# A change to a kernel

A Trainium2 kernel in raw Bass. Each change is traced through the code before it is run; then its result is given, and at the end why.

## The inputs

From the reference program:

~~~python
D_MODEL = 1024
BATCH = 1
SEQ = 512
DEPTH = 2
DEC_BATCH = 1
DEC_SEQ = 64
PAST_LEN = 512
CHUNK = 64
N_META = 16
Q_BLOCK = 128
N_EVEN = (DEPTH + 1) // 2
N_ODD = DEPTH // 2
HG_HEADS = 4
HG_DK = 128
HG_DV = 128
HG_QK = HG_HEADS * HG_DK
HG_VO = HG_HEADS * HG_DV
FOX_HEADS = 4
FOX_DH = 128
FOX_W = FOX_HEADS * FOX_DH
FOX_FORGET_INIT = 2.0
EVEN_IN = 2 * HG_QK + 2 * HG_VO + 3 * FOX_W + FOX_HEADS
EVEN_OUT = HG_VO + FOX_W
MLA_HEADS = 8
MLA_Q_LORA = 512
MLA_KV_LORA = 256
MLA_NOPE = 128
MLA_ROPE = 64
MLA_V = 128
ODD_IN = MLA_Q_LORA + MLA_KV_LORA + MLA_ROPE
ROPE_BASE = 10000.0
N_EXPERTS = 16
N_GROUPS = 4
EXPERTS_PER_GROUP = N_EXPERTS // N_GROUPS
TOP_K = 2
D_EXPERT = 256
ALPHA = (2 * DEPTH) ** 0.25
BETA = (8 * DEPTH) ** -0.25
LN_EPS = 1e-5
RMS_EPS = 1e-6
kernel_name = 'hybrid_streaming_encoder_step'
~~~

The reference program's inputs, by name, type and shape:

~~~text
x_prompt: float32 [1, 512, 1024]
x_sample: float32 [1, 64, 1024]
state_hgrn2: float32 [1, 1, 4, 128, 128]
cache_fox_k: float32 [1, 1, 512, 4, 128]
cache_fox_v: float32 [1, 1, 512, 4, 128]
cache_fox_logf: float32 [1, 1, 512, 4]
cache_mla_ckv: float32 [1, 1, 512, 256]
cache_mla_kpe: float32 [1, 1, 512, 64]
meta_tokens: float32 [16, 1024]
even_w_in: float32 [1, 1024, 3588]
hg_lb_logits: float32 [3, 512]
hg_norm_g: float32 [1, 4, 128]
fox_forget_bias: float32 [1, 4]
even_w_out: float32 [1, 1024, 1024]
mla_w_in: float32 [1, 1024, 832]
mla_q_norm_g: float32 [1, 512]
mla_kv_norm_g: float32 [1, 256]
mla_w_uq: float32 [1, 512, 1536]
mla_w_uk: float32 [1, 256, 8, 128]
mla_w_uv: float32 [1, 256, 8, 128]
mla_w_out: float32 [1, 1024, 1024]
ln_mix_g: float32 [2, 1024]
ln_mix_b: float32 [2, 1024]
ln_ffn_g: float32 [2, 1024]
ln_ffn_b: float32 [2, 1024]
router_w: float32 [1024, 16]
router_bias: float32 [16]
moe_w_gate: float32 [2, 16, 1024, 256]
moe_w_up: float32 [2, 16, 1024, 256]
moe_w_down: float32 [2, 16, 256, 1024]
~~~

## The kernel

This version passes the check below. Parts that the changes do not touch are left out, as marked.

~~~python
from contextlib import ExitStack
import numpy as np
import concourse.bass as bass
from concourse import mybir
F32 = mybir.dt.float32
BF16 = mybir.dt.bfloat16
I32 = mybir.dt.int32
ALU = mybir.AluOpType
ACT = mybir.ActivationFunctionType
AX = mybir.AxisListType.X
D = 1024
KD = D // 128
SEQ, NS, NM, PAST = 512, 64, 16, 512
TILES = [128, 128, 128, 128, NS + NM]
NT = len(TILES)
TOK = sum(TILES)
PAD = 128 * NT
META0 = SEQ + NS
HH, FH, MH = 4, 4, 8
DH = 128
QL, KVL, NOPE, ROPE = 512, 256, 128, 64
NE, DE = 16, 256
ALPHA = 4.0 ** 0.25
LN_EPS, RMS_EPS = 1e-5, 1e-6
# ... lines 25 to 84 left out
    def __init__(self, sem, keys, step=1):
        self.sem = sem
# ... lines 87 to 92 left out
        self.eng, self.sem, self.n = eng, sem, 0
# ... lines 94 to 103 left out
def build_step(nc, const_where, consts, a, o):
# ... lines 105 to 110 left out
    with ctx:
# ... lines 112 to 115 left out
        def signal(name, keys, step=1):
            return Signal(sem(name), keys, step)
# ... lines 118 to 126 left out
        ident, reset = const("ident"), const("reset")
# ... lines 128 to 132 left out
        mixT = sb("mixT", [128, 4, TOK])
        ring = sb("ring", [128, 6 * SLOT])
        xr = sb("xr", [128, 2, D])
        rb = sb("rb", [128, 2, D])
        lng = sb("lng", [128, 2, D])
# ... lines 138 to 141 left out
        arena = sb("arena", [128, ARENA])
# ... lines 143 to 149 left out
        class Region:
            def __init__(self, start=0):
                self.n = start
            def take(self, words):
                v = arena[:, self.n:self.n + words]
                self.n += words
                assert self.n <= ARENA, self.n
                return v
# ... lines 158 to 193 left out
        probs = [r1.take(592), r1.take(592), rb[:, 0, 0:592]]
        diag = [r1.take(128), r1.take(128), rb[:, 1, 0:128]]
        pT = r1.take(2 * 640).rearrange("p (b t) -> p b t", b=2)
        r2 = Region()
        cqT = r2.take(4 * TOK).rearrange("p (k t) -> p k t", k=4)
        ckT = r2.take(2 * TOK).rearrange("p (k t) -> p k t", k=2)
        ckpT = r2.take(2 * PAST).rearrange("p (k t) -> p k t", k=2)
        peT, pepT = r2.take(KCOL), r2.take(PAST)
        qpT = r2.take(4 * TOK).rearrange("p (k t) -> p k t", k=4)
        qnT = r2.take(4 * TOK).rearrange("p (k t) -> p k t", k=4)
        knT = r2.take(4 * KCOL).rearrange("p (k t) -> p k t", k=4)
        knpT = r2.take(4 * PAST).rearrange("p (k t) -> p k t", k=4)
        r3 = Region(r2.n)
        mv_ = r2.take(9 * 512).rearrange("p (j n) -> p j n", j=9)
        assert r2.n <= ARENA - ATT
        cqb = r3.take(2 * 512).rearrange("p (b n) -> p b n", b=2)
        cvb = r3.take(2 * 256).rearrange("p (b n) -> p b n", b=2)
        kpb = r3.take(2 * 128).rearrange("p (b n) -> p b n", b=2)
        qpb = r3.take(2 * 512).rearrange("p (b n) -> p b n", b=2)
        squares = arena[:, r3.n - 2 * 512:r3.n]
        assert r3.n <= r2.n
        r3 = Region(r2.n - 4608 - 4 * PAST)
        pst = r3.take(4 * 384).rearrange("p (b n) -> p b n", b=4)
        rtmp = arena[:, ARENA - 1024:ARENA].rearrange("p (b n) -> p b n", b=4)
        r4 = Region()
        wexp = r4.take(6 * SLOT)
        xg = r4.take(2 * D).rearrange("p (b n) -> p b n", b=2)
        xgT = r4.take(2 * D).rearrange("p (b k n) -> p b k n", b=2, k=KD)
        yb = r4.take(2 * D).rearrange("p (b n) -> p b n", b=2)
        eg = r4.take(2 * 256).rearrange("p (b n) -> p b n", b=2)
        hb = r4.take(2 * 256).rearrange("p (b n) -> p b n", b=2)
        hT = r4.take(2 * 256).rearrange("p (b n) -> p b n", b=2)
        oneh = r4.take(2 * 5 * 64).bitcast(BF16).rearrange("p (b i t) -> p b i t", b=2, i=NT)
        r5 = Region()
        yg = r5.take(2 * NT * D).rearrange("p (i c n) -> p i c n", i=NT, c=2)
        wdiag = r5.take(2 * NT * 128).rearrange("p (i c t) -> p i c t", i=NT, c=2)
        adiag = r5.take(128)
        x_far = [mixT[:, :, :].rearrange("p k t -> p (k t)")[:, n * D:n * D + D] for n in range(2)]
        x_far.append(r4.take(D))
        qng = r4.take(QL + KVL)
        def residual(s, i):
            return x_far[i - 2] if s % 2 == 1 and i >= 2 else xr[:, i % 2, :]
# ... lines 236 to 242 left out
        lst = col(24).rearrange("p (b c) -> p b c", b=2)
        lmv = col(4).rearrange("p (b c) -> p b c", b=2)
        lrs = col(4).rearrange("p (b c) -> p b c", b=2)
# ... lines 246 to 254 left out
        wts = col(2 * NT).rearrange("p (c i) -> p c i", c=2)
# ... lines 256 to 270 left out
        def ticket(key, pair=None):
            if pair is None:
                pair = alt[0] % 2
                alt[0] += 1
            order[pair].append(key)
            pair_of[key] = pair
# ... lines 277 to 310 left out
        for n, (_, h, i) in enumerate(fox_units):
# ... lines 312 to 315 left out
            ticket(("PT", n), 2 + n % 2)
        IX_GROUPS = [range(e, e + 2) for e in range(0, NE, 2)]
        LAST_IX = len(IX_GROUPS) - 1
        def plan_out(l):
            for i in range(NT):
                ticket(("wo", l, i))
                ticket(("T", 2 * l, i), 2)
                ticket(("lg", l, i), 3)
            ticket(("rk", l), 0)
            for g in range(len(IX_GROUPS)):
                ticket(("ix", l, g), 3)
            if l == 1:
# ... lines 328 to 342 stand in the diff
            ticket(("pt", j), 3)
        for i in range(NT):
            ticket(("qp", i))
            ticket(("qt", i), 2)
        for g in range(2):
            for h in range(4):
                ticket(("qn", g, h))
                ticket(("kn", g, h))
                ticket(("knp", g, h))
            for j in range(9):
                ticket(("mv", g, j))
# ... lines 354 to 366 left out
        pe_full = Pairs("full")
        ps_free = Pairs("free")
        before = {}
# ... lines 370 to 372 left out
        def claim(pe, key):
            if key in before:
                pe.wait_ge(*ps_free[before[key]])
            return psum[pair_of[key]]
        def filled(eng, key):
            eng.wait_ge(*pe_full[key])
# ... lines 379 to 383 left out
                return ps_free[self.key_of(k)]
        id_in = signal("identity_loaded", ["all"], 16)
        cst_in = signal("constants_loaded", ["all"], 32)
# ... lines 387 to 395 stand in the diff
        lb_done = signal("lower_bound_logits_ready", ["max"])
        lb_e = signal("lower_bound_exps_ready", ["exp"])
        v_sb = Written(lambda i: ("v", i))
# ... lines 399 to 439 left out
        class Exps:
            def __getitem__(self, n):
                return ex_fox[n] if att_units[n][0] == "fox" else ps_free[("S", n)]
# ... lines 443 to 446 left out
        oT_ps = signal("oT_in_psum", list(range(N_ATT)))
        lnk = [(s, i) for s in range(4) for i in range(NT)]
# ... lines 449 to 455 stand in the diff
        x_st = [signal(f"rows_stored{b}", [(s, i) for s in range(4) for i in range(b, NT, 2)], 16)
                for b in range(2)]
        lng_in = signal("ln_params_loaded", list(range(4)), 32)
# ... lines 459 to 493 left out
        yg_in = [signal(f"token_rows_gathered{i}", [0, 1], 32) for i in range(NT)]
# ... lines 495 to 500 left out
        def item(name, slot, nslots, src, last):
            k, n = src.shape[1], src.shape[2]
            view = ring[:, slot * SLOT:slot * SLOT + k * n].rearrange("p (k n) -> p k n", k=k)
            items.append((name, slot, nslots, src, last, view))
        for name, c, slot, last in (("f", 1, 0, ("f", 3)), ("v", 2, 2, ("v", 4)), ("q", 0, 4, ("q", 3)),
                                    ("g", 3, 2, ("g", 4)), ("fq", 4, 2, ("fq", 3)), ("fk", 5, 0, ("fk", 4)),
                                    ("fv", 6, 4, ("fv", 4))):
            item(name, slot, 2, w_in_d[:, :, 512 * c:512 * c + 512], last)
        wo_d = [a[n][0].rearrange("(k p) n -> p k n", p=128) for n in ("even_w_out", "mla_w_out")]
        item(("wo", 0, 0), 2, 2, wo_d[0][:, :, 0:512], ("wo", 0, 4))
        item(("wo", 0, 1), 0, 2, wo_d[0][:, :, 512:1024], ("wo", 0, 4))
        n_items0 = len(items)
        item("mi0", 0, 2, mi_d[:, :, 0:512], ("mi", 4))
# ... lines 514 to 522 stand in the diff
            it = next(x for x in items if x[0] == name)
            pe.wait_ge(*w_in[it[1]][name])
            return it[5]
# ... lines 526 to 532 left out
        def token_halves(view):
            return view.rearrange("p (s t) -> p s t", s=2)[:, :, 0:TOK // 2]
# ... lines 535 to 556 left out
        def pairs(view, L):
            part = list(view.ap[0])
            both = bass.AP(view.tensor, view.offset, [part, [2 * L, 64 // L], [PAD + L, 2], [1, L]])
# ... lines 560 to 563 left out
        def _(sp):
            def load_item(n):
                name, slot, _, src, _, view = items[n]
                for last in earlier_users(n):
                    sp.wait_ge(*pe_full[last])
                sp.dma_start(view, src).then_inc(w_in[slot].sem, 16)
            def load_expert(l, e):
                gu, dn = expert_place(e)
                s = we_in[e % 4].sem
                sp.dma_start(gu[:, :, 0:DE], gate_d[l * NE + e]).then_inc(s, 16)
                sp.dma_start(gu[:, :, DE:2 * DE], up_d[l * NE + e]).then_inc(s, 16)
                sp.dma_start(dn, down_d[l * NE + e]).then_inc(s, 16)
            for i in (0, 2):
                sp.dma_start(x_in[:, i, :], a["x_prompt"][0, 128 * i:128 * i + 128, :]).then_inc(x_loaded[i].sem, 16)
            sp.dma_start(x_in[0:NS, 4, :], a["x_sample"][0]).then_inc(x_loaded[4].sem, 16)
            sp.dma_start(x_in[NS:NS + NM, 4, :], a["meta_tokens"]).then_inc(x_loaded[4].sem, 16)
            for n in range(n_items0):
                load_item(n)
            for l in range(2):
                last_att = 19 if l == 0 else N_ATT - 1
                sp.wait_ge(*oT_ps[last_att])
                if l == 0:
                    sp.wait_ge(*fv_st["all"])
                    for b in range(2):
                        sp.wait_ge(fk_st[b].sem, fk_st[b].total)
                    sp.wait_ge(*st_hg["all"])
                    sp.wait_ge(*lf_st["all"])
                else:
                    for b in range(2):
                        sp.wait_ge(mi_st[b].sem, mi_st[b].total)
                load_expert(l, 2)
                load_expert(l, 3)
                sp.wait_ge(*pe_full[("wo", l, 4)])
                load_expert(l, 0)
                load_expert(l, 1)
                for e in range(NE):
                    if e + 4 < NE:
                        sp.wait_ge(*dn_ps[(l, e)])
                        load_expert(l, e + 4)
                    sp.wait_ge(*y_sa[(l, e)])
                    sp.wait_ge(*y_sd[(l, e)])
                    sp.dma_start(y_rows[l][128 * e:128 * e + 128, :], yb[:, e % 2, :]).then_inc(y_st[e % 2].sem, 16)
# ... lines 606 to 609 left out
                sp.wait_ge(*ix_sb[(l, LAST_IX)])
                count = sp.value_load(ovi[0:1, 0:1], min_val=0, max_val=NOV)
                with sp.Fori(0, NOV) as b:
                    with sp.If(count > b):
                        sp.wait_ge(*dn_ps[(l, 14)])
                        sp.wait_ge(mk["id"], b + 1)
                        sp.sem_inc(mk["turn"], 1)
                        ex = sp.value_load(ovi[0:1, 1:2], min_val=0, max_val=NE - 1)
                        gu, dn = expert_place(2)
                        le = ex + l * NE
                        sp.dma_start(gu[:, :, 0:DE], gate_d[bass.ds(le, 1)].rearrange("o p k n -> p (o k) n")
                                     ).then_inc(mk["w"], 16)
                        sp.dma_start(gu[:, :, DE:2 * DE], up_d[bass.ds(le, 1)].rearrange("o p k n -> p (o k) n")
                                     ).then_inc(mk["w"], 16)
                        sp.dma_start(dn, down_d[bass.ds(le, 1)].rearrange("o p k n -> p (o k) n")
                                     ).then_inc(mk["w"], 16)
                        sp.wait_ge(mk["y"], b + 1)
                        sp.dma_start(y_rows[l][bass.ds(b * 128 + NE * 128, 128), :], yb[:, 0, :]
                                     ).then_inc(mk["st"], 16)
# ... lines 629 to 634 stand in the diff
                sp.wait_ge(s.sem, s.total)
        @block.gpsimd
        def _(pool):
# ... lines 638 to 641 left out
            def inverse_root(dst, src, eps, done):
                P, n = src.shape
                chain(pool.tensor_scalar(src, src, eps, None, ALU.add))
                pool.tensor_tensor(dst, src, neg_half[0:P, 0:n], ALU.pow).then_inc(done.sem, 1)
# ... lines 646 to 651 left out
            for u, (h, i) in enumerate(units):
# ... lines 653 to 655 left out
                if u >= 2:
                    pool.wait_ge(*pe_full[("A", u - 2)])
                for n, L in enumerate(LEVELS):
                    both, mid = pairs(bn[:, h % 2, 0, 128 * i:128 * i + 128], L)
# ... lines 660 to 675 left out
            pool.dma_start(vp, a["cache_fox_v"][0, 0].rearrange("(j p) h d -> p j (h d)", p=128)).then_inc(past_in.sem, 16)
            pool.dma_start(kps, a["cache_fox_k"][0, 0].rearrange("(j p) h d -> p j (h d)", p=128)).then_inc(past_in.sem, 16)
            pool.dma_start(lf[0:4, 0:PAST], a["cache_fox_logf"][0, 0].rearrange("t h -> h t"),
                           allow_slow_non_contiguous=True).then_inc(past_in.sem, 16)
# ... lines 680 to 693 left out
            pool.dma_start(fp[:, 0:NM], lf[0:4, PAST + META0:PAST + TOK], allow_slow_non_contiguous=True).then_inc(lf_st.sem, 16)
            pool.dma_start(flf_sample[0, 0].rearrange("t h -> h t"), lf[0:4, PAST + SEQ:PAST + META0],
                           allow_slow_non_contiguous=True).then_inc(lf_st.sem, 16)
            def load_residual(s, i):
                b, dst, sm = i % 2, residual(s, i), xr_in[i].sem
                if s % 2 == 1 and i >= 2:
                    pool.wait_ge(*pe_full[("wo", s // 2, 4)])
                elif i >= 2:
                    pool.wait_ge(*r_mv[(s, i - 2)])
                elif s > 0:
                    pool.wait_ge(*r_mv[(s - 1, i if s == 2 else 4 - b)])
# ... lines 705 to 709 left out
                else:
                    pool.wait_ge(*x_st[b][(s - 1, i)])
                    pool.dma_start(dst[0:TILES[i]], x_rows[s - 1][128 * i:128 * i + TILES[i], :]).then_inc(sm, 16)
            def load_ln_params(s):
                gn, bnm = (("ln_mix_g", "ln_mix_b"), ("ln_ffn_g", "ln_ffn_b"))[s % 2]
                if s > 0:
# ... lines 716 to 727 stand in the diff
                    pool.dma_start(x_rows[s][128 * i:128 * i + P, :], t[0:P, :]).then_inc(x_st[i % 2].sem, 16)
                elif i < 4:
                    pool.dma_start(y_prompt[0, 128 * i:128 * i + 128, :], t).then_inc(x_st[i % 2].sem, 16)
                else:
# ... lines 732 to 737 stand in the diff
                    load_residual(s, 0)
                    load_residual(s, 1)
                for i in range(NT):
                    layer_norm_row(s, i)
            def gather_rows(l, i):
                P = TILES[i]
                for c in range(2):
                    pool.indirect_dma_start(
                        yg[0:P, i, c, :], None, y_rows[l],
                        bass.IndirectOffsetOnAxis(ap=posi[0:P, c, i:i + 1], axis=0)).then_inc(yg_in[i].sem, 16)
            def experts(l):
                for b in range(2):
                    last = (2 * l, 4 if b == 0 else 3)
                    pool.wait_ge(*x_st[b][last])
# ... lines 752 to 767 left out
                with pool.Fori(0, NOV) as b:
                    with pool.If(count > b):
# ... lines 770 to 775 left out
                        pool.wait_ge(m["st"], b * 16 + 16)
                pool.wait_ge(*zero_st["all"])
# ... lines 778 to 781 left out
            pool.wait_ge(*zero_st["all"])
            pool.wait_ge(*g_sb[4])
            layer_norm_rows(0)
            experts(0)
# ... lines 786 to 801 stand in the diff
                store_rows(i, cvb[:, i % 2, :], ckv_prompt[0, 0], ckv_sample[0, 0], mi_st[i % 2].sem)
                store_rows(i, kpb[:, i % 2, 0:ROPE], kpe_prompt[0, 0], kpe_sample[0, 0], mi_st[i % 2].sem)
            layer_norm_rows(2)
# ... lines 805 to 807 left out
        def _(pe):
            def transpose_tile(s, i, src):
                P = TILES[i]
                ps = claim(pe, ("T", s, i))
                for k in range(KD):
                    last = pe.transpose(ps[:, 128 * k:128 * k + P], src[0:P, 128 * k:128 * k + 128], ident[0:P, 0:P])
                last.then_inc(pe_full.sem(("T", s, i)), 1)
            def to_tokens(key, i, w, n, chunks=KD, src=None, sl=None):
# ... lines 816 to 820 left out
                last.then_inc(pe_full.sem(key), 1)
            def to_features(key, w, src, ncol):
                ps = claim(pe, key)
                chunks = src.shape[1]
                n = ncol if ncol <= 512 else ncol // 2
                for s in range(ncol // n):
                    for k in range(chunks):
                        last = pe.matmul(ps[0:w.shape[2], 512 * s:512 * s + n], w[:, k, :], src[:, k, n * s:n * s + n],
                                         start=(k == 0), stop=(k == chunks - 1))
                last.then_inc(pe_full.sem(key), 1)
            pe.wait_ge(*id_in["all"])
            for i in range(NT):
                pe.wait_ge(*x_loaded[i]["all"])
                transpose_tile(-1, i, x_in[:, i, :])
            pe.wait_ge(*evac[("T", -1, 4)])
            pe.wait_ge(*evac[("T", -1, 3)])
# ... lines 837 to 841 left out
            def unit_a(u):
# ... lines 843 to 850 left out
                pe.matmul(ps[0:P, 896:896 + P], qk[:, h % 2, 0, c0:c0 + P], qk[:, h % 2, 1, c0:c0 + P],
                               start=True, stop=True).then_inc(pe_full.sem(("A", u)), 1)
            def unit_b(u):
# ... lines 854 to 858 left out
                pe.transpose(kdT_bank[0:P, :], kd[:, h % 2, c0:c0 + P], ident).then_inc(kdT_ps.sem, 1)
# ... lines 860 to 864 left out
                if i == 4:
                    pe.wait_ge(*state_in["all"])
# ... lines 867 to 880 left out
            def unit_c(u):
# ... lines 882 to 885 left out
                pe.transpose(ogT_bank[:, 0:P], og[0:P, u % 2, :], ident[0:P, 0:P]).then_inc(ogT_ps.sem, 1)
            def fk_step(i):
                to_tokens(("fk", i), i, weights(pe, "fk"), 512)
            def project(kind, n, ks):
# ... lines 890 to 897 left out
                if KD - 1 in ks:
                    last.then_inc(pe_full.sem(key), 1)
# ... lines 900 to 918 left out
            for i in range(1, NT + 1):
# ... lines 920 to 925 left out
                for h in range(4):
                    last = pe.transpose(ps[:, 128 * h:128 * h + P], fks[0:P, j % 2, 128 * h:128 * h + 128], ident[0:P, 0:P])
                last.then_inc(pe_full.sem(("fkt", j)), 1)
# ... lines 929 to 935 stand in the diff
                    last = pe.transpose(ps[:, 128 * h:128 * h + 128], kps[:, j, 128 * h:128 * h + 128], ident)
                last.then_inc(pe_full.sem(("kp", j)), 1)
            def att_scores(n):
# ... lines 939 to 944 left out
                if kind == "fox":
# ... lines 946 to 952 left out
                for lo, cols in parts:
                    if i < 4:
                        ks = [k_[:, done:done + cols] for k_ in keys]
                        first = NM + 512 - (NM + W) + done
# ... lines 957 to 965 left out
                last.then_inc(pe_full.sem(("S", n)), 1)
            def att_transpose(n):
# ... lines 968 to 977 left out
                last.then_inc(pe_full.sem(("PT", n)), 1)
# ... lines 979 to 994 left out
            def attention(first, last):
                for n in range(first, last + 3):
                    if n < last:
                        kind, h, i = att_units[n]
                        if kind == "fox" and i == 0:
                            for s in range(2):
# ... lines 1001 to 1007 left out
                                m.then_inc(pe_full.sem(("nf", h, s)), 1)
# ... lines 1009 to 1021 left out
            def out_and_experts(l):
# ... lines 1023 to 1026 left out
                for i in range(NT):
# ... lines 1028 to 1035 left out
                    last.then_inc(pe_full.sem(("wo", l, i)), 1)
# ... lines 1037 to 1052 left out
                last.then_inc(pe_full.sem(("rk", l)), 1)
# ... lines 1054 to 1057 left out
                pe.wait_ge(*ps_free[("T", 2 * l, 4)])
                experts(l)
            def slot_tokens(l, g):
# ... lines 1061 to 1066 left out
                last.then_inc(pe_full.sem(("ix", l, g)), 1)
            def combine(l, i):
                P, s = TILES[i], 2 * l + 1
                ps = claim(pe, ("cb", l, i))
                pe.wait_ge(*wd_sb[l])
                pe.wait_ge(*xr_in[i][(s, i, 0)])
                pe.wait_ge(*yg_in[i][l])
                for half in (slice(0, 512), slice(512, 1024)):
                    pe.matmul(ps[0:P, half], adiag[0:P, 0:P], residual(s, i)[0:P, half], start=True, stop=False)
                    pe.matmul(ps[0:P, half], wdiag[0:P, i, 0, 0:P], yg[0:P, i, 0, half], start=False, stop=False)
                    last = pe.matmul(ps[0:P, half], wdiag[0:P, i, 1, 0:P], yg[0:P, i, 1, half], start=False, stop=True)
                last.then_inc(pe_full.sem(("cb", l, i)), 1)
            def normed_tile(l, i):
                pe.wait_ge(*r_sb[(2 * l, i)])
                transpose_tile(2 * l, i, rb[:, i % 2, :])
            def router_logits(l, i):
                P = TILES[i]
                pe.wait_ge(*evac[("T", 2 * l, i)])
# ... lines 1085 to 1088 left out
                last.then_inc(pe_full.sem(("lg", l, i)), 1)
# ... lines 1090 to 1176 left out
            wq, wkv = weights(pe, "mi0"), weights(pe, "mi1")
            def latents_t(i):
                P = TILES[i]
                pe.wait_ge(*mi_sb[i])
                ps = claim(pe, ("mt", i))
                for k in range(4):
                    pe.transpose(ps[:, 128 * k:128 * k + P], cqb[0:P, i % 2, 128 * k:128 * k + 128], ident[0:P, 0:P])
# ... lines 1184 to 1191 stand in the diff
                transpose_tile(1, i, rb[:, i % 2, :])
                pe.wait_ge(*evac[("T", 1, i)])
                ps = claim(pe, ("mi", i))
                for w, lo, n in ((wq, 0, 512), (wkv, 512, 320)):
                    for k in range(KD):
                        last = pe.matmul(ps[0:P, lo:lo + n], xT[:, k, 128 * i:128 * i + P], w[:, k, :],
                                         start=(k == 0), stop=(k == KD - 1))
# ... lines 1199 to 1214 stand in the diff
                ps = claim(pe, ("qt", i))
                for k in range(4):
                    last = pe.transpose(ps[:, 128 * k:128 * k + P], qpb[0:P, i % 2, 128 * k:128 * k + 128], ident[0:P, 0:P])
                last.then_inc(pe_full.sem(("qt", i)), 1)
            for i in range(NT):
                P = TILES[i]
# ... lines 1221 to 1239 stand in the diff
                    ps = claim(pe, ("mv", g, j))
                    P = TILES[j] if j < 5 else 128
                    src = ckT[:, :, 128 * j:128 * j + P] if j < 5 else ckpT[:, :, 128 * (j - 5):128 * (j - 5) + 128]
                    for k in range(2):
                        last = pe.matmul(ps[0:P, 0:512], src[:, k, :], uv[:, k, 512 * g:512 * g + 512],
                                         start=(k == 0), stop=(k == 1))
                    last.then_inc(pe_full.sem(("mv", g, j)), 1)
# ... lines 1247 to 1256 left out
        def _(act):
# ... lines 1258 to 1278 left out
            act.wait_ge(*pe_full[("T", -1, 3)])
            act.dma_start(ss_, a["state_hgrn2"][0, 0].rearrange("h k v -> k h v")).then_inc(state_in.sem, 16)
            act.wait_ge(*lb_done["max"])
            act.activation(tl, tl, ACT.Exp).then_inc(lb_e.sem, 1)
            def q_copy(h):
                if h >= 2:
                    last = ("A", 5 * (h - 2) + 4)
                    act.wait_ge(*pe_full[last])
                copy(token_halves(qk[:, h % 2, 1, 0:TOK]), token_halves(filled(act, ("q", h)))).then_inc(ps_free.sem(("q", h)), 1)
            def f_exp(h):
                if h >= 1:
                    act.wait_ge(*b_sb[h - 1])
                act.activation(token_halves(ft[:, 0, 0:TOK]), token_halves(filled(act, ("f", h))), ACT.Exp, scale=-1.0).then_inc(ps_free.sem(("f", h)), 1)
            def f_log(h):
                act.wait_ge(*f_sig[h])
                act.activation(ft[:, 2, 0:TOK], ft[:, 0, 0:TOK], ACT.Ln).then_inc(f_ln.sem, 1)
            def b_steps(h):
                b = h % 2
                act.wait_ge(*b_sb[h])
                act.mul(bn[:, b, 0, :], bn[:, b, 1, :], -1.0).then_inc(nb_sb.sem, 1)
# ... lines 1299 to 1311 left out
            def unit_b(u):
# ... lines 1313 to 1321 left out
                st = hstat[0:P, 2 * b:2 * b + 1]
                act.activation(junk[0:P, 0:128], o_bank[0:P, :], ACT.Square, scale=DH ** -0.5, accum_out=st).then_inc(o_ms.sem, 1)
            def unit_c(u):
# ... lines 1325 to 1327 left out
                copy(mixT[:, h, 128 * i:128 * i + P], ogT_bank[:, 0:P]).then_inc(ogT_sb.sem, 1)
            def copy_scaled(dst, key, n, scale):
                ps = filled(act, key)
                src = ps[:, 0:n] if n <= 512 else token_halves(ps)
                act.mul(dst if n <= 512 else token_halves(dst), src, scale).then_inc(ps_free.sem(key), 1)
            def fk_copy(i):
                P, key = TILES[i], ("fk", i)
                if i == 0:
                    act.wait_ge(*st_hg["all"])
                    act.wait_ge(*og_sb[19])
                    act.wait_ge(*ogT_ps[19])
                if i >= 2:
                    act.wait_ge(*pe_full[("fkt", i - 2)])
# ... lines 1341 to 1395 left out
            def att_exp(n):
# ... lines 1397 to 1406 left out
                else:
                    act.wait_ge(*pe_full[("PT", n - 3)])
# ... lines 1409 to 1412 left out
                                              accum_out=rsum[0:P, b:b + 1]).then_inc(ps_free.sem(("S", n)), 1)
# ... lines 1414 to 1427 left out
            def out_and_experts(l):
# ... lines 1429 to 1454 left out
                count = act.value_load(ovi[0:1, 0:1], min_val=0, max_val=NOV)
                with act.Fori(0, NOV) as b:
# ... lines 1457 to 1467 stand in the diff
                    evac_tile(1, i)
                    P, b = TILES[i], i % 2
# ... lines 1470 to 1474 left out
                    act.activation(squares[0:P, 0:QL], ps[0:P, 0:QL], ACT.Square, scale=QL ** -0.5, accum_out=mst[0:P, b, 0:1])
                    act.activation(squares[0:P, QL:QL + KVL], ps[0:P, QL:QL + KVL], ACT.Square, scale=KVL ** -0.5,
# ... lines 1477 to 1495 left out
            for g in range(2):
# ... lines 1497 to 1504 left out
                if g == 0:
                    for b in range(2):
                        act.wait_ge(mi_st[b].sem, mi_st[b].total)
                    act.wait_ge(*pe_full[("qt", 4)])
# ... lines 1509 to 1514 left out
        def _(dve):
            chain = Chain(dve, c_dve)
            tt, ts, stt, copy = dve.tensor_tensor, dve.tensor_scalar, dve.scalar_tensor_tensor, dve.tensor_copy
# ... lines 1518 to 1529 left out
            dve.wait_ge(*lbl_in["all"])
            chain(dve.tensor_reduce(mx4, tl.rearrange("p j c -> p c j"), AX, ALU.max))
            tt(tl, tl, mx4.unsqueeze(1).to_broadcast([128, 3, 4]), ALU.subtract).then_inc(lb_done.sem, 1)
# ... lines 1533 to 1543 left out
            def f_steps(h):
# ... lines 1545 to 1550 left out
                if h >= 2:
                    last = ("A", 5 * (h - 2) + 4)
                    dve.wait_ge(*pe_full[last])
                chain(tt(qk[:, b, 0, 0:TOK], f2, f1, ALU.mult))
                ts(f0, f1, omlb[:, h:h + 1], lb[:, h:h + 1], ALU.mult, ALU.add).then_inc(f_sig.sem, 1)
# ... lines 1556 to 1559 left out
            def decayed(h):
# ... lines 1561 to 1564 left out
                tt(kd[:, b, 0:TOK], kd[:, b, 0:TOK], qk[:, b, 0, 0:TOK], ALU.mult).then_inc(qe_sb.sem, 1)
            def levels(u):
                h, i = units[u]
                dve.wait_ge(*de_sb[u])
                for n, L in enumerate(LEVELS):
                    both, _ = pairs(qk[:, h % 2, 0, 128 * i:128 * i + 128], L)
# ... lines 1571 to 1586 left out
            def unit_b(u):
# ... lines 1588 to 1590 left out
                if i == 4:
                    dve.wait_ge(*state_in["all"])
# ... lines 1593 to 1604 left out
            dve.wait_ge(*cst_in["all"])
# ... lines 1606 to 1614 left out
            for u in range(20):
# ... lines 1616 to 1623 left out
                if u == 19:
                    dve.wait_ge(*zero_st["all"])
                    ps = filled(dve, ("lf", 0))
                    ts(token_halves(l1[0:4, :]), token_halves(ps[0:4, :]), fb4[0:4, :], None, ALU.add).then_inc(ps_free.sem(("lf", 0)), 1)
# ... lines 1628 to 1633 left out
            dve.wait_ge(*st_hg["all"])
            dve.wait_ge(*ogT_ps[19])
            for h in range(4):
                copy(sel4[0:4, h, :], ident[0:4, h:h + 1].to_broadcast([4, 128]))
# ... lines 1638 to 1644 stand in the diff
                ff[0:4, lo:hi], ones[0:4, 0:1].to_broadcast([4, hi - lo]), lf[0:4, lo:hi], init, ALU.mult, ALU.subtract)
            scan_of(0, PAST, 0.0)
            chain(scan_of(own + META0, own + TOK, 0.0))
            scan_of(own, own + SEQ, ff[0:4, own + TOK - 1:own + TOK])
            scan_of(own + SEQ, own + META0, ff[0:4, PAST - 1:PAST]).then_inc(lf_sb.sem, 1)
            def att_max(n):
# ... lines 1651 to 1653 left out
                if kind == "fox" and i == 0:
# ... lines 1655 to 1668 left out
                if kind == "fox":
                    if n >= 3:
                        dve.wait_ge(*pe_full[("PT", n - 3)])
# ... lines 1672 to 1674 left out
                    ts(nmax[0:P, b:b + 1], amax[0:P, b:b + 1], -1.0, None, ALU.mult).then_inc(mx_sb.sem, 1)
                else:
                    dve.tensor_reduce(nmax[0:P, b:b + 1], src, AX, ALU.max, negate=True).then_inc(mx_sb.sem, 1)
            def att_scale(n):
                P, b = TILES[att_units[n][2]], n % 3
                dve.wait_ge(*ex_sb[n])
                if n >= 3:
                    dve.wait_ge(*pe_full[("PT", n - 3)])
                chain(dve.reciprocal(rinv[0:P, b:b + 1], rsum[0:P, b:b + 1]))
                ts(diag[b][0:P, 0:P], ident[0:P, 0:P], rinv[0:P, b:b + 1], None, ALU.mult).then_inc(dg_sb.sem, 1)
# ... lines 1685 to 1707 left out
            def layer_norm_tile(s, i):
                l, P, b = s // 2, TILES[i], i % 2
                r, src = rb[0:P, b, :], rb[0:P, b, :]
                if (s, i) > (0, 1):
                    ps_, pi = (s, i - 2) if i >= 2 else (s - 1, 4 if b == 0 else 3)
                    dve.wait_ge(*x_st[b][(ps_, pi)])
                    if ps_ < 3:
                        dve.wait_ge(*pe_full[("T", ps_, pi)])
                if s % 2 == 0:
                    key = ("wo", l, i)
                    dve.wait_ge(*xr_in[i][(s, i, 1 if (s == 0 and i == 4) else 0)])
                    stt(r, xr[0:P, b, :], ALPHA, filled(dve, key)[0:P, :], ALU.mult, ALU.add).then_inc(ps_free.sem(key), 1)
                    dve.wait_ge(*ps_free[key])
                else:
                    key = ("cb", l, i)
                    src = filled(dve, key)[0:P, :]
                st = lst[0:P, b, :]
                dve.bn_stats(st[:, 0:6], src[:, 0:512])
                chain(dve.bn_stats(st[:, 6:12], src[:, 512:1024]))
                dve.bn_aggr(lmv[0:P, b, :], st).then_inc(r_mv.sem, 1)
                dve.wait_ge(*lng_in[s])
                dve.wait_ge(*r_mv[(s, i)])
                centred = stt(r, src, lmv[0:P, b, 0:1], lng[0:P, 0, :], ALU.subtract, ALU.mult)
                if s % 2 == 1:
                    centred.then_inc(ps_free.sem(key), 1)
                    dve.wait_ge(*ps_free[key])
                else:
                    chain(centred)
                dve.wait_ge(*r_rs[(s, i)])
                stt(r, r, lrs[0:P, b, 1:2], lng[0:P, 1, :], ALU.mult, ALU.add).then_inc(r_sb.sem, 1)
# ... lines 1738 to 1787 left out
            def slots_and_weights(l):
                for c, sel in ((0, sel1), (1, R[4])):
                    chain(tt(R[3], sel, sc_, ALU.mult))
                    chain(dve.tensor_reduce(wts[:, c, :], R[3], AX, ALU.add))
                chain(tt(t5a, wts[:, 0, :], wts[:, 1, :], ALU.add))
# ... lines 1793 to 1798 stand in the diff
                chain(dve.tensor_tensor_scan(ovend, const("ones")[:, 0:NE], ovn, 0.0, ALU.mult, ALU.add))
                copy(ovi[:, 0:1], ovend[:, NE - 1:NE])
                chain(tt(cnt, ovend, ovn, ALU.subtract))
                chain(ts(cnt, cnt, 128.0, float(NE * 128 - 128), ALU.mult, ALU.add))
                chain(tt(ovn, const("base"), cnt, ALU.subtract))
                chain(ts(R[6], R[5], 128.0, None, ALU.is_lt))
# ... lines 1805 to 1816 left out
            def slot_tokens(l, g):
# ... lines 1818 to 1821 left out
                stt(slotf[:, es], ps[:, es, 0], 128.0, slotf[:, es], ALU.mult, ALU.add).then_inc(ps_free.sem(key), 1)
# ... lines 1823 to 1918 left out
            def latents(i):
# ... lines 1920 to 1926 left out
                if i >= 2:
                    dve.wait_ge(*pe_full[("mt", i - 2)])
                    dve.wait_ge(mi_st[b].sem, 32 * (i // 2))
                stt(cqb[0:P, b, :], ps[0:P, 0:QL], mst[0:P, b, 2:3], qng[0:P, 0:QL], ALU.mult, ALU.mult)
                stt(cvb[0:P, b, :], ps[0:P, QL:QL + KVL], mst[0:P, b, 3:4], qng[0:P, QL:QL + KVL], ALU.mult, ALU.mult)
# ... lines 1932 to 1935 left out
                tt(rt(P, 3)[:, 0:32], x2, cos[0:P, i, :], ALU.mult).then_inc(ps_free.sem(key), 1)
                dve.wait_ge(*ps_free[key])
                for lo in (0, 64):
# ... lines 1939 to 1949 stand in the diff
                P, b, key = TILES[i], i % 2, ("qp", i)
                ps = filled(dve, key)[0:P, 0:512].rearrange("p (h s d) -> p h s d", h=MH, s=2)
                v = lambda n: rt(P, n).rearrange("p (h d) -> p h d", h=MH)
                cs, sn = (t[0:P, i, :].unsqueeze(1).to_broadcast([P, MH, 32]) for t in (cos, sin))
                if i >= 1:
                    dve.wait_ge(*qp_sb[i - 1])
                if i >= 2:
                    dve.wait_ge(*pe_full[("qt", i - 2)])
# ... lines 1958 to 1975 left out
_OUTS = [(1, SEQ, D), (1, NS, D), (1, 1, HH, DH, DH), (1, 1, _L, FH, DH), (1, 1, _L, FH, DH), (1, 1, _L, FH),
         (1, 1, _L, KVL), (1, 1, _L, ROPE), (1, 1, HH, DH, DH), (1, 1, NS, FH, DH), (1, 1, NS, FH, DH),
         (1, 1, NS, FH), (1, 1, NS, KVL), (1, 1, NS, ROPE)]
def kernel(**inputs):
# ... lines 1980 to 1982 left out
    blob, where = shape_constants()
    arrays, args = {"shape_constants": blob}, {}
# ... lines 1985 to 1990 stand in the diff
    build_step(nc, where, consts, args, outs)
    r = _run(nc, [arrays], core_ids=[0])
    return tuple(r.results[0][f"out_{i}"] for i in range(len(_OUTS)))
~~~

## The check

Each version is built for the chip and then run in the instruction-level simulator with its race detector on. The run must end, and the outputs must be finite and agree with the reference within bounds. A version can fail by a data race, a semaphore race, a deadlock, NaN or inf, wrong values, a read of memory that it has not written, or a refusal by the build. The simulator fills memory that was never written with NaN and refuses most reads of bytes that still belong to an earlier tile.

## Change 1, to the kernel above

~~~diff
--- before.py
+++ after.py
@@ -328,15 +328,11 @@
                 for i in range(NT):
                     ticket(("cb", l, i))
         plan_out(0)
-        ticket(("cb", 0, 0), 3)
-        ticket(("cb", 0, 1), 0)
         for i in range(NT):
             ticket(("T", 1, i), 2)
             ticket(("mi", i), 1 - i % 2)
             if i >= 1:
                 ticket(("mt", i - 1), 2)
-            if i + 2 < NT:
-                ticket(("cb", 0, i + 2), 3)
         ticket(("mt", NT - 1), 2)
         alt[0] = 0
         for j in range(4):
@@ -387,9 +383,8 @@
         cst_b = signal("constants_ready", ["dve"])
         lbl_in = signal("lower_bound_logits_loaded", ["all"], 16)
         vec_in = signal("vectors_loaded", ["all"], 16 * 5)
-        state_in = signal("states_loaded", ["all"], 16)
-        past_in = signal("past_fox_loaded", ["all"], 48)
-        pastm_in = signal("past_mla_loaded", ["all"], 48)
+        state_in = signal("states_then_q_rope_weights_loaded", ["all", "q_rope"], 16)
+        past_in = signal("past_loaded", ["fox", "mla"], 48)
         mg_in = signal("mla_gains_loaded", ["all"], 32)
         x_loaded = [signal(f"x_loaded{i}", ["all"], 32 if i == 4 else 16) for i in range(NT)]
         evac = Written(lambda k: k)
@@ -449,7 +444,8 @@
         xr_in = [signal(f"residual_loaded{i}", [(s, i, c) for s in range(4)
                                                 for c in range(2 if (s == 0 and i == 4) else 1)], 16)
                  for i in range(NT)]
-        wd_sb = signal("weight_diagonals_written", [0, 1])
+        wd_sb = signal("weight_diagonals_written", [1])
+        cb_sb = signal("token_rows_combined", [(i, w) for i in range(NT) for w in ("first", "both", "centred")])
         r_mv = signal("ln_stats_ready", lnk)
         r_rs = signal("ln_scale_ready", lnk)
         r_sb = signal("ln_written", lnk)
@@ -514,9 +510,11 @@
         item("mi1", 2, 2, mi_d[:, :, 512:832], ("mi", 4))
         item("uk", 4, 1, a["mla_w_uk"][0].rearrange("(k p) h d -> p k (h d)", p=128), ("knp", 1, 3))
         item("uv", 5, 1, a["mla_w_uv"][0].rearrange("(k p) h d -> p k (h d)", p=128), ("mv", 1, 8))
-        item("uq", 0, 3, a["mla_w_uq"][0].rearrange("(k p) n -> p k n", p=128), ("qn", 1, 3))
-        item(("wo", 1, 0), 3, 2, wo_d[1][:, :, 0:512], ("wo", 1, 4))
-        item(("wo", 1, 1), 0, 2, wo_d[1][:, :, 512:1024], ("wo", 1, 4))
+        uq_d = a["mla_w_uq"].rearrange("(k p) n -> p k n", p=128)
+        item("uq", 0, 2, uq_d[:, :, MH * ROPE:], ("qn", 1, 3))
+        item(("wo", 1, 0), 2, 2, wo_d[1][:, :, 0:512], ("wo", 1, 4))
+        item(("wo", 1, 1), 4, 2, wo_d[1][:, :, 512:1024], ("wo", 1, 4))
+        uqr = mixT[:, :, :].rearrange("p k t -> p (k t)")[:, 0:4 * MH * ROPE].rearrange("p (k n) -> p k n", k=4)
         w_in = [signal(f"weights_loaded{s}", [it[0] for it in items if it[1] == s], 16) for s in range(6)]
         w_ff = sb("w_ff", [128, KD, 4])
         def weights(pe, name):
@@ -629,6 +627,8 @@
                         sp.wait_ge(mk["st"], b * 16 + 16)
                         sp.sem_inc(mk["turn"], 1)
                 if l == 0:
+                    sp.wait_ge(*cb_sb[(3, "first")])
+                    sp.dma_start(uqr, uq_d[:, :, 0:MH * ROPE]).then_inc(state_in.sem, 16)
                     for n in range(n_items0 + 4, len(items)):
                         load_item(n)
             for s in (st_hg, fv_st, lf_st, *fk_st, *mi_st, *x_st, *y_st):
@@ -716,12 +716,14 @@
                     pool.wait_ge(*r_sb[(s - 1, 4)])
                 pool.dma_start(lng[:, 0, :], a[gn][s // 2].partition_broadcast(128)).then_inc(lng_in.sem, 16)
                 pool.dma_start(lng[:, 1, :], a[bnm][s // 2].partition_broadcast(128)).then_inc(lng_in.sem, 16)
-            def layer_norm_row(s, i):
+            def scale_row(s, i):
                 P, b = TILES[i], i % 2
                 pool.wait_ge(*r_mv[(s, i)])
-                inverse_root(lrs[0:P, b, 1:2], lmv[0:P, b, 1:2], LN_EPS, r_rs)
+                inverse_root(lrs[0:P, b, 1:2], lmv[0:P, b, 1:2], LN_EPS / ALPHA ** 2 if s == 1 else LN_EPS, r_rs)
                 if i + 3 < NT and s % 2 == 1:
                     gather_rows(s // 2, i + 3)
+            def store_row(s, i):
+                P = TILES[i]
                 pool.wait_ge(*r_sb[(s, i)])
                 t = rb[:, i % 2, :]
                 if s < 3:
@@ -732,6 +734,9 @@
                     pool.dma_start(y_sample[0], t[0:NS, :]).then_inc(x_st[i % 2].sem, 16)
                 if i + 2 < NT and s % 2 == 0:
                     load_residual(s, i + 2)
+            def layer_norm_row(s, i):
+                scale_row(s, i)
+                store_row(s, i)
             def layer_norm_rows(s):
                 if s % 2 == 0:
                     load_ln_params(s)
@@ -786,16 +791,18 @@
             pool.dma_start(qng[:, 0:QL], a["mla_q_norm_g"][0].partition_broadcast(128)).then_inc(mg_in.sem, 16)
             pool.dma_start(qng[:, QL:QL + KVL], a["mla_kv_norm_g"][0].partition_broadcast(128)).then_inc(mg_in.sem, 16)
             layer_norm_row(1, 0)
-            layer_norm_row(1, 1)
+            scale_row(1, 1)
             for i in range(NT):
+                if i + 1 < NT:
+                    store_row(1, i + 1)
                 if i + 2 < NT:
-                    layer_norm_row(1, i + 2)
+                    scale_row(1, i + 2)
                 P, b = TILES[i], i % 2
                 if i == 3:
-                    pool.dma_start(pst[:, :, 0:256], a["cache_mla_ckv"][0, 0].rearrange("(j p) n -> p j n", p=128)).then_inc(pastm_in.sem, 16)
+                    pool.dma_start(pst[:, :, 0:256], a["cache_mla_ckv"][0, 0].rearrange("(j p) n -> p j n", p=128)).then_inc(past_in.sem, 16)
                     for c in range(2):
                         pool.dma_start(pst[:, :, 256 + 64 * c:320 + 64 * c],
-                                       a["cache_mla_kpe"][0, 0].rearrange("(j p) n -> p j n", p=128)).then_inc(pastm_in.sem, 16)
+                                       a["cache_mla_kpe"][0, 0].rearrange("(j p) n -> p j n", p=128)).then_inc(past_in.sem, 16)
                 pool.wait_ge(*mi_ms[i])
                 inverse_root(mst[0:P, b, 2:4], mst[0:P, b, 0:2], RMS_EPS, mi_a)
                 pool.wait_ge(*mi_sb[i])
@@ -929,7 +936,7 @@
             w = weights(pe, "fv")
             for i in range(NT):
                 to_tokens(("fv", i), i, w, 512)
-            pe.wait_ge(past_in.sem, 48)
+            pe.wait_ge(*past_in["fox"])
             for j in range(4):
                 ps = claim(pe, ("kp", j))
                 for h in range(4):
@@ -1184,8 +1191,6 @@
                 for k in range(2):
                     pe.transpose(ps[:, 512 + 128 * k:512 + 128 * k + P], cvb[0:P, i % 2, 128 * k:128 * k + 128], ident[0:P, 0:P])
                 pe.transpose(ps[:, 768:768 + P], kpb[0:P, i % 2, :], ident[0:P, 0:P]).then_inc(pe_full.sem(("mt", i)), 1)
-            combine(0, 0)
-            combine(0, 1)
             for i in range(NT):
                 P = TILES[i]
                 pe.wait_ge(*r_sb[(1, i)])
@@ -1199,16 +1204,14 @@
                 last.then_inc(pe_full.sem(("mi", i)), 1)
                 if i >= 1:
                     latents_t(i - 1)
-                if i + 2 < NT:
-                    combine(0, i + 2)
             latents_t(NT - 1)
-            pe.wait_ge(pastm_in.sem, 48)
+            pe.wait_ge(*past_in["mla"])
             for j in range(4):
                 ps = claim(pe, ("pt", j))
                 for k in range(3):
                     last = pe.transpose(ps[:, 128 * k:128 * k + 128], pst[:, j, 128 * k:128 * k + 128], ident)
                 last.then_inc(pe_full.sem(("pt", j)), 1)
-            uq = weights(pe, "uq")
+            pe.wait_ge(*state_in["q_rope"])
             def rope_t(i):
                 P = TILES[i]
                 pe.wait_ge(*qp_sb[i])
@@ -1221,19 +1224,18 @@
                 pe.wait_ge(*mt_sb[i])
                 ps = claim(pe, ("qp", i))
                 for k in range(4):
-                    rope_cols = uq[:, k, :].rearrange("p (h n) -> p h n", h=MH)[:, :, NOPE:NOPE + ROPE]
-                    last = pe.matmul(ps[0:P, 0:512], cqT[:, k, 128 * i:128 * i + P], rope_cols,
+                    last = pe.matmul(ps[0:P, 0:512], cqT[:, k, 128 * i:128 * i + P], uqr[:, k, :],
                                      start=(k == 0), stop=(k == 3))
                 last.then_inc(pe_full.sem(("qp", i)), 1)
                 if i >= 1:
                     rope_t(i - 1)
             rope_t(NT - 1)
-            uk, uv = weights(pe, "uk"), weights(pe, "uv")
+            uq, uk, uv = weights(pe, "uq"), weights(pe, "uk"), weights(pe, "uv")
             pe.wait_ge(*pt_sb[3])
             for g in range(2):
                 for h in range(4):
                     hd = 4 * g + h
-                    to_features(("qn", g, h), uq[:, :, 192 * hd:192 * hd + 128], cqT, TOK)
+                    to_features(("qn", g, h), uq[:, :, 128 * hd:128 * hd + 128], cqT, TOK)
                     to_features(("kn", g, h), uk[:, :, 128 * hd:128 * hd + 128], ckT, TOK)
                     to_features(("knp", g, h), uk[:, :, 128 * hd:128 * hd + 128], ckpT, PAST)
                 for j in range(9):
@@ -1457,11 +1459,12 @@
                     with act.If(count > b):
                         act.wait_ge(m["gu"], b + 1)
                         act.activation(eg[:, 0, :], psum[1][:, 0:256], ACT.Exp, scale=-1.0).then_inc(m["ex"], 1)
-                act.mul(adiag, ident, ALPHA)
-                for i in range(NT):
-                    for c in range(2):
-                        last = act.mul(wdiag[:, i, c, :], ident, wts[:, c, i:i + 1])
-                last.then_inc(wd_sb.sem, 1)
+                if l == 1:
+                    act.mul(adiag, ident, ALPHA)
+                    for i in range(NT):
+                        for c in range(2):
+                            last = act.mul(wdiag[:, i, c, :], ident, wts[:, c, i:i + 1])
+                    last.then_inc(wd_sb.sem, 1)
             out_and_experts(0)
             for i in range(NT + 1):
                 if i < NT:
@@ -1638,7 +1641,7 @@
             dve.wait_ge(*ps_free[("lf", 0)])
             stt(l2[0:4, :], l1[0:4, :], -1.0, l1[0:4, :], ALU.mult, ALU.max).then_inc(lf_x.sem, 1)
             dve.wait_ge(*lf_l["x"])
-            dve.wait_ge(past_in.sem, 48)
+            dve.wait_ge(*past_in["fox"])
             chain(stt(lf[0:4, PAST:PAST + TOK], l1[0:4, :], 0.0, l2[0:4, :], ALU.min, ALU.subtract))
             own, ones = PAST, const("ones")
             scan_of = lambda lo, hi, init: dve.tensor_tensor_scan(
@@ -1793,6 +1796,8 @@
                 chain(ts(t5a, t5a, 1e-37, None, ALU.max))
                 chain(dve.reciprocal(t5a, t5a))
                 chain(tt(wts, wts, t5a.unsqueeze(1).to_broadcast([128, 2, NT]), ALU.mult))
+                if l == 0:
+                    chain(ts(wts, wts, 1.0 / ALPHA, None, ALU.mult))
                 chain(ts(ovn, cnt, 128.0, None, ALU.is_gt))
                 for m in (256.0, 384.0, 512.0):
                     chain(stt(ovn, cnt, m, ovn, ALU.is_gt, ALU.add))
@@ -1939,11 +1944,48 @@
                     tt(kpb[0:P, b, lo:lo + 32], rt(P, 0)[:, 0:32], rt(P, 1)[:, 0:32], ALU.subtract)
                     last = tt(kpb[0:P, b, lo + 32:lo + 64], rt(P, 2)[:, 0:32], rt(P, 3)[:, 0:32], ALU.add)
                 last.then_inc(mi_sb.sem, 1)
-            layer_norm_tile(1, 0)
-            layer_norm_tile(1, 1)
+            def combine_tile(i):
+                P = TILES[i]
+                acc, second = yg[0:P, i, 0, :], yg[0:P, i, 1, :]
+                dve.wait_ge(*xr_in[i][(1, i, 0)])
+                dve.wait_ge(*yg_in[i][0])
+                stt(acc, acc, wts[0:P, 0, i:i + 1], residual(1, i)[0:P, :], ALU.mult, ALU.add).then_inc(cb_sb.sem, 1)
+                dve.wait_ge(*cb_sb[(i, "first")])
+                stt(acc, second, wts[0:P, 1, i:i + 1], acc, ALU.mult, ALU.add).then_inc(cb_sb.sem, 1)
+            def combined_stats(i):
+                P, b = TILES[i], i % 2
+                acc, st = yg[0:P, i, 0, :], lst[0:P, b, :]
+                dve.wait_ge(*cb_sb[(i, "both")])
+                if i >= 2:
+                    dve.wait_ge(*r_sb[(1, i - 2)])
+                dve.bn_stats(st[:, 0:6], acc[:, 0:512])
+                chain(dve.bn_stats(st[:, 6:12], acc[:, 512:1024]))
+                dve.bn_aggr(lmv[0:P, b, :], st).then_inc(r_mv.sem, 1)
+                dve.wait_ge(*r_mv[(1, i)])
+                if i == 0:
+                    dve.wait_ge(*lng_in[1])
+                stt(acc, acc, lmv[0:P, b, 0:1], lng[0:P, 0, :], ALU.subtract, ALU.mult).then_inc(cb_sb.sem, 1)
+            def combined_norm(i):
+                P, b = TILES[i], i % 2
+                before = (1, i - 2) if i >= 2 else (0, 4 - b)
+                dve.wait_ge(*x_st[b][before])
+                dve.wait_ge(*pe_full[("T", *before)])
+                dve.wait_ge(*cb_sb[(i, "centred")])
+                dve.wait_ge(*r_rs[(1, i)])
+                stt(rb[0:P, b, :], yg[0:P, i, 0, :], lrs[0:P, b, 1:2], lng[0:P, 1, :],
+                    ALU.mult, ALU.add).then_inc(r_sb.sem, 1)
+            combine_tile(0)
+            combined_stats(0)
+            combine_tile(1)
+            combined_norm(0)
+            combined_stats(1)
             for i in range(NT):
                 if i + 2 < NT:
-                    layer_norm_tile(1, i + 2)
+                    combine_tile(i + 2)
+                if i + 1 < NT:
+                    combined_norm(i + 1)
+                if i + 2 < NT:
+                    combined_stats(i + 2)
                 latents(i)
             dve.wait_ge(*mi_sb[NT - 1])
             for i in range(NT):
@@ -1985,6 +2027,10 @@
     consts = nc.dram_tensor("shape_constants", blob.shape, F32, kind="ExternalInput").ap()
     for name in _INS:
         x = np.ascontiguousarray(inputs[name])
+        if name == "mla_w_uq":
+            heads = x[0].reshape(QL, MH, NOPE + ROPE)
+            x = np.concatenate([heads[:, :, NOPE:].reshape(QL, MH * ROPE),
+                                heads[:, :, :NOPE].reshape(QL, MH * NOPE)], 1)
         arrays[f"in_{name}"] = x
         args[name] = nc.dram_tensor(f"in_{name}", x.shape, mybir.dt.from_np(x.dtype), kind="ExternalInput").ap()
     outs = [nc.dram_tensor(f"out_{i}", s, F32, kind="ExternalOutput").ap() for i, s in enumerate(_OUTS)]
~~~

### Trace

1. Hunks in order.
 - Tickets: the `("cb", 0, i)` claims leave PSUM pairs 3 and 0.
 - Signals: `state_in` gains "q_rope", and `past_in` carries "fox" and "mla".
 - `wd_sb` keeps key 1, and `cb_sb` is new with 15 keys.
 - Items: `uq` takes ring slots 0-1, the layer-1 `wo` halves take slots 2-3 and 4-5, and `uqr` is a view of `mixT`.
 - SP: waits `cb_sb[(3, "first")]`, then loads `uqr`.
 - Pool: `layer_norm_row` is split into `scale_row` and `store_row`, eps is divided by ALPHA² at s=1, and the MLA past loads move to `past_in`.
 - PE: `combine(0, i)` is removed, `qp` reads `uqr`, and `qn` columns become `128 * hd`.
 - ACT: the diagonals are written only at l == 1.
 - DVE: `wts` is divided by ALPHA at l == 0; `combine_tile`, `combined_stats` and `combined_norm` work in `yg`.
 - Host: `mla_w_uq` columns are permuted into a 2-D array.

2. Does `cb_sb` count in key order? Keys run (0,first)=1, (0,both)=2, (0,centred)=3, (1,first)=4. DVE issues tile 0: 1, 2; stats 0: 3; tile 1: 4, 5; norm 0: none; stats 1: 6. Trip i=0 gives tile 2: 7, 8 and stats 2: 9. Trip i=1 gives 10, 11, 12; trip i=2 gives 13, 14, 15. Counts and keys agree.

3. `state_in`: the ACT load brings 16 and the SP load brings 32. Could the second load satisfy the first wait? It is issued only after `cb_sb[(3, "first")]`, long after DVE and PE passed "all" in the recurrent units. `past_in`: three DMAs make 48, and one plus two more make 96. The MLA loads are issued at Pool's i == 3, after layer 0. Both close.

4. `uqr` covers words 0..2047 of `mixT`, which are exactly `x_far[0]` and `x_far[1]`, the residuals of tiles 2 and 3. `combine_tile(3)` waits `xr_in[3]` and reads its residual in the "first" instruction, value 10; tile 2 was read at 7. SP's wait on 10 closes both write-after-read cases. The next `mixT` writes evacuate attention results that PE produces after all `qp` matmuls.

5. Ring sizes: `item("f", ...)` is 8 × 512 = 4096 words in two slots, so SLOT is 2048. `uq` is 4 × 1024 = 4096, two slots; `uk` is 2 × 1024, one slot; a `wo` half is 8 × 512, two slots. Slots 2-3 were `mi1`, and 4-5 were `uk` and `uv`. The body of `earlier_users` is left out and takes the overlap from the items. The host permutation places rope at columns 0..511 and head hd's nope part at 512 + 128·hd, matching `uq_d[:, :, MH * ROPE:]` and `128 * hd`.

6. Arithmetic: dividing the sum by ALPHA gives residual + (w/ALPHA)·y. Layer norm of a value divided by ALPHA, with eps divided by ALPHA², equals the old result. `wts` is scaled only at l == 0, and `combine(1, i)` still has `adiag` and the unscaled weights. `wd_sb[1]` is the one remaining key.

7. Does the new pipeline deadlock? Pool's `layer_norm_row(1, 0)` needs r_mv(1,0), gathers row 3, then needs r_sb(1,0). DVE's norm 0 waits r_rs(1,0), which Pool gives before its r_sb wait. `scale_row(1, 1)` gathers row 4. At Pool i=0, `store_row(1, 1)` needs norm 1 and `scale_row(1, 2)` needs stats 2; both precede `latents(0)` on DVE. DVE's norm 2 waits x_st(1,0), T(1,0) and r_rs(1,2), all already reachable. Last trip: norm 4 comes at i=3, before `latents(3)`. SP's wait on 10 needs only yg row 3. There is no cycle.

8. Small buffers. `lmv` and `lst` slot 0 are rewritten by stats 2 after `r_sb[(1, 0)]`; `lrs` slot 0 is rewritten after r_mv(1,2), which follows that. `rb` slot b is guarded by x_st and T of `before`. `xr` for s=2 is reloaded after r_mv(1,i), which follows "first". `lng` is reloaded after r_sb(1,4). All close.

9. Arena lifetime of `yg`. `r5 = Region()` starts at word 0. Row i, choice c starts at 2048·i + 1024·c, so the accumulator of tile 2 is words 4096..5119. In `r2`, `cqT` is 0..2367, `ckT` 2368..3551, `ckpT` 3552..4575, and `peT` starts at 4576. So `peT` words 0..543 are the upper half of `yg[:, 2, 0, :]`. Is that accumulator finished with before `peT` is first written?

10. The `peT` data comes from `pe.transpose(ps[:, 768:768 + P], kpb...)`, key ("mt", i). In the old code PE issued combine 0, 1, then mi 0, combine 2, mi 1, mt 0. Anything waiting for mt 0 therefore followed PE's last read of yg row 2, and DVE normalised from PSUM into `rb`. That order closed the overlap, and it goes away with `combine`.

11. New DVE order around tile 2: trip i=0 is combine 2, norm 1, stats 2 (which writes the centred values back to `acc`), `latents(0)`. Trip i=1 is combine 3, then norm 2, whose `stt(rb[0:P, b, :], yg[0:P, i, 0, :], ...)` reads words 4096..5119. Then stats 3 and `latents(1)`.

12. `latents(0)` increments `mi_sb`. PE has done T(1,0), mi 0, T(1,1), mi 1, which of the `r_sb` counts need r_sb(1,0) and r_sb(1,1) only. It then passes `pe.wait_ge(*mi_sb[i])` with i = 0 and fills mt 0. The evacuation of mt 0 writes tile 0's columns of `cqT`, `ckT` and `peT`. Nothing printed makes mt 0 wait for r_sb(1,2): PE meets that wait only afterwards, for T(1,2). Meanwhile DVE is in combine 3, two 1024-element instructions, with norm 2 still ahead.

13. Do tile 0's `peT` columns fall in the first 544? Attention takes keys from column 0 over meta plus prompt (`k_[:, done:done + cols]`), so the first prompt tile lies near column 0 or 16, words about 4576..4720. That is inside tile 2's accumulator. The mt evacuation lines are left out; the ACT loop `for i in range(NT + 1)` runs one trip longer than the tiles, which fits ACT evacuating mt i-1. On ACT the write is unordered with DVE's read. If DVE held it inside `latents(1)`, behind norm 2 and a wait that covers norm 2, it would be protected.

14. Other overlaps: `cqT` columns of tile 0 end at word 1903, in row 0, already normalised. `ckT` touches row 1, whose norm 1 precedes `latents(0)`. mt 1 follows `latents(1)`, hence norm 2. `pst` and `cqb` lie above the 10240 words of `yg`. Only mt 0 against norm 2 stays open.

15. PSUM: mi 1 on pair 0 loses its predecessor cb(0,1). It is reached only after r_sb(1,1), which depends on gathered expert rows, so earlier pair-0 readers are done.

16. Weighing: counts, deadlock, layout and arithmetic hold. The one fault found is the `peT` write for tile 0 while DVE has still to read the centred row of tile 2 from the same words, with no semaphore between them. The forecast is a data race in SBUF, resting on ACT performing that evacuation in left-out lines.

Verdict before the run: it fails with a data race (chance of passing: 30 in 100).

### Result

The version failed with a data race.

~~~text
RaceCondition: Single-core race (core 0)
WRITE(arena) without proper synchronization with prior op READ(arena) which is DVE instruction #805, but this WRITE is only synchronized with DVE instructions through #802.
Prior Instruction I-8749 : DVE TensorScalarPtr wait:S[ln_scale_ready]>=8 out=[dt.float32@rb_set:[[2048, 128], [1, 1024]]] in=[dt.float32@arena_set+4096:[[23552, 128], [1, 1024]], dt.float32@small_set+89:[[768, 128], [1, 1]], dt.float32@lng_set+1024:[[2048, 128], [1, 1024]]] op0=AluOpType.mult reverse0=False op1=AluOpType.add reverse1=False apply_transpose=False is_tensor_scalar_addr=False is_scalar_tensor_tensor=True is_tensor_tensor_scan=False negate_second_output=False  update:S[ln_written]++1
Current Instruction I-6404 : ACT TensorCopy out=[dt.float32@arena_set+4592:[[23552, 128], [1, 128]]] in=[dt.float32@pair2_set+768:[[1024, 128], [1, 128]]]  update:S[pair2_free]++1
~~~

## Trying a fix

Step 12 found this fault. DVE #805, waiting for `ln_scale_ready` >= 8, is tile 2's norm reading arena +4096. I-6404 is ACT's `peT` copy to +4592, ordered only through #802. PE must wait for `r_sb[(1, 2)]` before filling mt 0.

~~~diff
--- before.py
+++ after.py
@@ -1204,4 +1204,6 @@
                 last.then_inc(pe_full.sem(("mi", i)), 1)
                 if i >= 1:
+                    if i == 1:
+                        pe.wait_ge(*r_sb[(1, 2)])
                     latents_t(i - 1)
             latents_t(NT - 1)
~~~

ACT copies mt 0 only after PE fills it, and PE now follows norm 2. Norm 2 needs T(1,0), its store and the scale from Pool, none of which needs mt 0, and `latents(0)` needs only mi 0, so no cycle appears. Later mt tiles already follow `latents(1)`. The count of `r_sb` is unchanged. The remaining risk is a second race hidden behind the first in left-out lines. Chance of passing: 85 in 100.

The patched version passed the check.

The run confirms that holding PE before mt 0 until `r_sb[(1, 2)]` closes the race without deadlock in the simulator; the patched version was not run on a chip. The patch cures the fault, but it also orders the `cqT` and `ckT` copies of tile 0 after norm 2. "PE must wait" is too strict: a wait for `r_sb[(1, 2)]` on ACT before its `peT` copy would order the same pair (not run). The forecast's "`latents(0)` needs only mi 0" is false: it also reads `mst[0:P, b, 2:3]`, written by Pool, and `qng`.

## Why change 1 failed

A compute engine's write that reuses SBUF words must be ordered after their last reader, by semaphores or an explicit drain, or by a chain of these with one engine's queue order. DVE became the last reader of row 2, while PE fills mt 0 after a count that DVE gives earlier. Before the change, PE's queue held `combine(0, 2)` ahead of `latents_t(0)`.

A chip is exposed too: the Trainium skill's architecture page says engines run in parallel and order only through semaphores. If ACT writes first, row 2 is corrupted (not run).

The trace in hindsight. The forecast before the first run was right. Steps 9 to 13 decided it. Step 7 is false in "SP's wait on 10 needs only yg row 3": (3, "first") also needs `xr_in[3]` and stands behind `combined_norm(1)`, `combined_stats(2)` and `latents(0)` on DVE. Step 13 inferred ACT as the evacuating engine and the key column from left-out lines; the message settles both, ACT and word 4592. Step 5 leaned on the unprinted body of `earlier_users`. The patched version keeps the rest of the change and passes, which supports the closures in steps 2 to 8 only for the simulator.

To carry over. When work on an aliased buffer moves from one engine to another, list each later writer of the same words and recheck that it is ordered after the new last reader, since the old engine's queue order may have been the only guard.
